# A change to a kernel

A Trainium2 kernel in Tile. Each change is traced through the code before it is run; then its result is given, and at the end why.

## The inputs

From the reference program:

~~~python
D_MODEL = 1024
BATCH = 1
SEQ = 512
DEPTH = 2
GRID_W = 64
CTX_LEN = 256
EPS = 1e-6
N_BRANCH = 4
BRANCH_W = D_MODEL // 2
CHUNK = GRID_W
CONV_W = 4
CONV_LEFT = 2
RG_W = BRANCH_W
RG_BLOCKS = 8
RG_BW = RG_W // RG_BLOCKS
RG_C = 8.0
GLA_H = 4
GLA_DK = BRANCH_W // (2 * GLA_H)
GLA_DV = BRANCH_W // GLA_H
GLA_RANK = 16
GLA_GATE_NORM = 16.0
HG_H = 4
HG_DK = 128
HG_DV = BRANCH_W // HG_H
ML_H = 4
ML_DK = BRANCH_W // ML_H
ML_DV = BRANCH_W // ML_H
N_GROUPS = 4
EXPERTS_PER_GROUP = 4
N_EXPERTS = N_GROUPS * EXPERTS_PER_GROUP
TOP_K = 2
D_EXPERT = D_MODEL // 2
MOE_BLOCK = 128
IN_WIDTH = sum(w for _, w in IN_PARTS)
kernel_name = 'hybrid_bidir_recurrent_hmoe_dit'
~~~

The reference program's inputs, by name, type and shape:

~~~text
x: float32 [1, 512, 1024]
c: float32 [1, 1024]
ctx: float32 [1, 256, 1024]
c_ctx: float32 [1024]
ada_w: float32 [2, 1024, 6144]
ada_b: float32 [2, 6144]
norm_mix_g: float32 [2, 1024]
norm_ffn_g: float32 [2, 1024]
w_in: float32 [2, 1024, 7216]
rg_conv_w: float32 [2, 4, 512]
rg_conv_b: float32 [2, 512]
rg_gate_w: float32 [2, 2, 2, 8, 64, 64]
rg_gate_b: float32 [2, 2, 2, 512]
rg_lambda: float32 [2, 2, 512]
gla_w_lr: float32 [2, 2, 16, 256]
gla_b_lr: float32 [2, 2, 256]
gla_norm_g: float32 [2, 128]
hgrn_lb_logits: float32 [2, 2, 512]
hgrn_norm_g: float32 [2, 128]
ml_conv_w: float32 [2, 4, 1024]
ml_conv_b: float32 [2, 1024]
ml_gate_b: float32 [2, 2, 2, 4]
ml_norm_g: float32 [2, 128]
w_branch: float32 [2, 4, 512, 1024]
w_merge: float32 [2, 1024, 4096]
b_merge: float32 [2, 4096]
w_out: float32 [2, 1024, 1024]
moe_w_group: float32 [2, 1024, 4]
moe_b_group: float32 [2, 4]
moe_w_expert: float32 [2, 1024, 16]
moe_b_expert: float32 [2, 16]
moe_w1: float32 [2, 16, 1024, 512]
moe_w3: float32 [2, 16, 1024, 512]
moe_w2: float32 [2, 16, 512, 1024]
final_norm_g: float32 [1024]
~~~

## The kernel

This version passes the check below. Parts that the changes do not touch are left out, as marked.

~~~python
from contextlib import ExitStack
import concourse.bass as bass
import concourse.tile as tile
from concourse import mybir
F32 = mybir.dt.float32
R32 = mybir.dt.float32r
BF16 = mybir.dt.bfloat16
I32 = mybir.dt.int32
AF = mybir.ActivationFunctionType
A = mybir.AluOpType
AX = mybir.AxisListType
PSUM = bass.MemoryType.PSUM
DRAM = bass.MemoryType.DRAM
ET = mybir.EngineType
D = 1024
KD = 8
NCTX = 256
NLAT = 512
TOK = NCTX + NLAT
NCH = TOK // 128
EPS = 1e-6
NE = 16
DE = 512
TW = 784
WT = 1024
OFF = {}
# ... lines 27 to 33 left out
PACK = (("norm_mix_g", 8), ("rg_conv_w", 16), ("rg_conv_b", 4), ("rg_gate_b", 16), ("rg_lambda", 8),
        ("gla_b_lr", 4), ("gla_norm_g", 1), ("hgrn_norm_g", 1), ("ml_norm_g", 1), ("ml_conv_w", 32),
        ("ml_conv_b", 8), ("norm_ffn_g", 8))
FFN_FIRST = False
class Carve:
    def __init__(self, k):
        self.k, self.cur, self.off = k, None, TW
    def tile(self, shape, dt=F32, name="", tag=None, bufs=1):
        n = 1
        for d in shape[1:]:
            n *= d
        w = n if dt != BF16 else (n + 1) // 2
        if self.off + w > TW:
            self.cur, self.off = self.k.t(), 0
        v = self.cur[: shape[0], self.off : self.off + w]
        self.off += w
        if dt != F32:
            v = v.bitcast(dt)[:, :n]
        if len(shape) == 3:
            v = v.rearrange("p (a b) -> p a b", b=shape[2])
        elif len(shape) == 4:
            v = v.rearrange("p (a b c) -> p a b c", b=shape[2], c=shape[3])
        return v
class Kern:
    def __init__(self, tc, ctx, ins, out):
# ... lines 59 to 64 left out
        self.V, self.S, self.G, self.T = nc.vector, nc.scalar, nc.gpsimd, nc.tensor
        self.cst = ctx.enter_context(tc.tile_pool(name="cst", bufs=1))
        self.wp = ctx.enter_context(tc.tile_pool(name="wp", bufs=1))
        self.dr = ctx.enter_context(tc.tile_pool(name="dr", bufs=1, space=DRAM))
        self.ps = ctx.enter_context(tc.tile_pool(name="ps", bufs=1, space=PSUM))
        self.n = 0
    def nm(self, s):
        self.n += 1
        return f"{s}{self.n}"
    def psum(self, tag):
        bufs = {"mm": 4, "sc": 2, "oo": 2}[tag]
        return self.ps.tile([128, 512], F32, name=self.nm(tag), tag=tag, bufs=bufs)
    def ct(self, shape, dt=F32, name="c"):
        return self.cst.tile(shape, dt, name=self.nm(name))
    def t(self):
        return self.mx.tile([128, TW], F32, name=self.nm("t"), tag="t", bufs=self.t_bufs)
    def tt(self):
        return self.t()[:, :TOK]
    def b24(self, dt=F32):
        return self.bp.tile([128, 8 * TOK], dt, name=self.nm("b"), tag="b24", bufs=3)
    def act(self, out, in_, func, scale=1.0, bias=0.0):
        if isinstance(bias, float) and bias not in (0.0, 1.0):
            bias = self.bias_col(bias)[: out.shape[0]]
        return self.S.activation(out, in_, func, bias=bias, scale=scale)
    def bias_col(self, v):
        if v not in self.bcols:
            c = self.ct([128, 1], name="bc")
            self.G.memset(c, v)
            self.bcols[v] = c
        return self.bcols[v]
    def consts(self):
        G, V = self.G, self.V
        self.bcols = {}
        self.ident = self.ct([128, 128], name="id")
        G.memset(self.ident, 1.0)
        G.affine_select(self.ident, self.ident, [[1, 128]], A.is_equal, 0.0, base=0, channel_multiplier=-1)
        ji = self.ct([128, 128], I32, name="ji")
        jj = self.ct([128, 128], I32, name="jj")
        G.iota(ji, [[1, 128]], base=0, channel_multiplier=0)
        G.iota(jj, [[0, 128]], base=0, channel_multiplier=1)
        V.tensor_tensor(ji, ji, jj, A.bitwise_xor)
        tmp = jj.bitcast(F32)
        self.lvl = {}
        for b in (8, 16, 32, 64):
# ... lines 109 to 111 left out
            V.tensor_tensor(m, m, tmp, A.mult)
            self.lvl[b] = m.bitcast(I32)
        self.dgm = {}
        for b in (8, 16):
            for d in (0, 1):
                m = self.ct([128, 128], name="dg")
                V.tensor_scalar(m, ji, float(b), None, A.is_lt)
                s = 1 if d == 0 else -1
                G.affine_select(m, m, [[s, 128]], A.is_ge, 0.0, base=0, channel_multiplier=-s)
                self.dgm[b, d] = m
        self.big = []
        for d in (0, 1):
            m = self.ct([128, 128], name="bg")
            G.memset(m, 0.0)
            s = 1 if d == 0 else -1
            G.affine_select(m, m, [[s, 128]], A.is_ge, 1e30, base=0, channel_multiplier=-s)
            self.big.append(m)
        self.mk = self.ct([128, TOK + 1], name="mk")
# ... lines 130 to 133 left out
        for d in (0, 1):
            m = self.ct([8, 1], name="sd")
            G.memset(m, 1.0)
            s = -1 if d == 0 else 1
            G.affine_select(m, m, [[0, 1]], A.is_ge, 0.0, base=3 if d == 0 else -4, channel_multiplier=s)
            self.seld.append(m)
    def params(self, l):
        ins, G, V, T = self.ins, self.nc.scalar if l == 0 else self.G, self.V, self.T
        rows = self.ct([128, 128], name="prow")
        P = {}
# ... lines 144 to 169 left out
        P = {k: cols[:, a : a + n] for k, (a, n) in P.items()}
# ... lines 171 to 222 left out
    def rsqrt(self, pool, x, n, scale):
        V = self.V
        w = pool.tile([128, 3, 24], F32, name=self.nm("rs"), tag="rs", bufs=3)
        a, y, z = w[:, 0, :n], w[:, 1, :n], w[:, 2, :n]
        V.tensor_scalar(a, x, scale, EPS, A.mult, A.add)
        V.tensor_scalar(y.bitcast(I32), a.bitcast(I32), 1, None, A.logical_shift_right)
        V.tensor_scalar(y.bitcast(I32), y.bitcast(I32), -1.0, float(0x5F3759DF), A.mult, A.add)
        for _ in range(3):
            V.scalar_tensor_tensor(z, y, -0.5, y, A.mult, A.mult)
            V.tensor_tensor(z, z, a, A.mult)
            V.scalar_tensor_tensor(y, z, 1.5, y, A.add, A.mult)
        return y
    def wt(self, dt=F32):
        return self.wp.tile([128, WT], dt, name=self.nm("w"), tag="w", bufs=9)
    def split(self, raw, eng=None):
        n = raw.shape[1]
        h = self.wt(R32)[:, :n]
        lo = self.wt(R32)[:, :n]
        self.S.copy(h, raw)
        (eng or self.V).tensor_tensor(lo, raw, h.bitcast(F32), A.subtract)
        return h, lo
    def wload(self, src, kt, nc_, eng=None):
        raw = self.wt()[:, : kt * nc_]
        (eng or self.nc.sync).dma_start(raw.rearrange("p (k n) -> p k n", n=nc_), src.rearrange("(k p) n -> p k n", p=128))
        h, lo = self.split(raw)
        return h.rearrange("p (k n) -> p k n", n=nc_), lo.rearrange("p (k n) -> p k n", n=nc_)
    def chunks(self, l):
        return ((0, 256), (256, 512)) if l == 0 else ((256, 512),)
    def proj(self, w, toks, kt=KD, x=None, M=128, c0=0):
        wh, wl = w
        xh, xl = x or self.u
        outs = [self.psum("mm")[:M, :n] for _, n in toks]
        for k in range(kt):
            for i, (a, b) in enumerate(((wh, xh), (wh, xl), (wl, xh))):
                for o, (t0, n) in zip(outs, toks):
                    self.T.matmul(o, a[:, k, c0 : c0 + M], b[:, k, t0 : t0 + n],
                                  start=(k == 0 and i == 0), stop=(k == kt - 1 and i == 2))
        return outs
    ALL = ((0, 256), (256, 512))
    def win(self, l, col, n=128):
        return self.ins["w_in"][l][:, col : col + n]
    def vproj(self, l, col, tiles, aug=False):
        w = [self.wload(self.ins["w_in"][l][512 * i : 512 * i + 512, col : col + 256], 4, 256) for i in (0, 1)]
        uh, ul = self.u
# ... lines 267 to 276 left out
    def evac(self, dst, outs, toks, func=AF.Copy, scale=1.0, bias=0.0, t0=0):
        for o, (a, n) in zip(outs, toks):
            self.act(dst[:, a - t0 : a - t0 + n], o, func, scale=scale, bias=bias)
    def ada_init(self):
        T, V = self.T, self.V
# ... lines 282 to 295 left out
        self.mod = [self.dr.tile([2, 6 * D], F32, name=f"mod{l}") for l in (0, 1)]
    def ada(self, l, P, groups, bias={}):
        for g in groups:
# ... lines 299 to 303 left out
            else:
                b = self.wp.tile([2, 512], F32, name=self.nm("ab"), tag="ab", bufs=2)
                self.G.dma_start(b, self.ins["ada_b"][l][sl].unsqueeze(0).to_broadcast([2, 512]))
            for q in range(4):
                raw = self.wt().rearrange("p (k n) -> p k n", n=512)
                self.nc.sync.dma_start(raw, self.ins["ada_w"][l][256 * q : 256 * q + 256, sl].rearrange("(k p) n -> p k n", p=128))
                for kk in range(2):
                    k = 2 * q + kk
                    self.T.matmul(ps, self.cc[:, k, :], raw[:, kk, :], start=k == 0, stop=k == 7)
            self.V.tensor_tensor(b, ps, b, A.add)
            if part in (0, 1, 3, 4):
# ... lines 315 to 325 left out
            if part == 4:
                gr = self.wp.tile([2, 512], F32, name=self.nm("ab"), tag="ab", bufs=2)
# ... lines 328 to 331 left out
    def modrow(self, dst, l, part, which):
        self.nc.sync.dma_start(dst, self.mod[l][which, part * D : part * D + D].unsqueeze(0).to_broadcast([128, D]))
    def norm_mix(self, l, pool, hget):
        V, S, G, T = self.V, self.S, self.G, self.T
        AB = self.AB[l]
        uh = self.b24(R32).rearrange("p (k t) -> p k t", t=TOK)
        ul = self.b24(R32).rearrange("p (k t) -> p k t", t=TOK)
        st = pool.tile([128, NCH], F32, name=self.nm("ss"), tag="ss", bufs=1)
        for c in range(0, NCH, 2):
            w = 1 if c < 2 else 0
            hs = []
            for j in (c, c + 1):
                h = hget(j)
                junk = pool.tile([128, D], BF16, name=self.nm("jk"), tag="jk", bufs=1)
                S.activation(junk, h, AF.Square, accum_out=st[:, j : j + 1])
                rs = self.rsqrt(pool, st[:, j : j + 1], 1, 1.0 / D)
                S.activation(h, h, AF.Copy, scale=rs)
                hs.append(h)
            ts = slice(c * 128, c * 128 + 256)
            for a in range(0, KD, 2):
                pt = self.psum("mm")
                for i in (0, 1):
                    for j in (0, 1):
                        T.transpose(pt[:, i * 256 + j * 128 : i * 256 + j * 128 + 128], hs[j][:, (a + i) * 128 : (a + i + 1) * 128], self.ident)
                u = pool.tile([128, 512], F32, name=self.nm("u"), tag="g", bufs=3)
                for i in (0, 1):
# ... lines 358 to 367 left out
    def yout(self, y, src, i):
        self.G.dma_start(y[i], src)
    def newy(self, l, br):
        n = TOK - self.chunks(l)[0][0]
        return self.dr.tile([4, 128, n], F32, name=f"y{l}{br}")
    def yload(self, l, y):
        t0 = self.chunks(l)[0][0]
        n = TOK - t0
        v = self.b24(R32).rearrange("p (a k t) -> p a k t", a=2, t=TOK)
        for i in range(4):
            for a, m in self.chunks(l):
                tm = self.mt()[:, :m]
                self.nc.sync.dma_start(tm, y[i][:, a - t0 : a - t0 + m])
                h = v[:, 0, i, a : a + m]
                self.S.copy(h, tm)
                self.V.tensor_tensor(v[:, 1, i, a : a + m], tm, h.bitcast(F32), A.subtract)
        return v[:, 0], v[:, 1]
    def mt(self):
        return self.mx.tile([128, 512], F32, name=self.nm("mt"), tag="mt", bufs=5)
    def rg(self, l, P):
        V, S, G, T = self.V, self.S, self.G, self.T
# ... lines 389 to 419 left out
        def second(f, bd, xb, z):
# ... lines 421 to 423 left out
            for d in (0, 1):
                th = []
                for g in (0, 1):
                    tg = next(pool8)
                    i = (2 * d + g) * 4 + f
                    for a, nn in self.ALL:
                        ps = self.psum("mm")[:, :nn]
                        T.matmul(ps, bd[:, 2 * d + g], xb[:, a : a + nn], start=True, stop=True)
                        self.act(tg[:, a : a + nn], ps, AF.Tanh, scale=0.5, bias=P["hgate_b"][:, i : i + 1])
                    th.append(tg)
# ... lines 434 to 468 left out
    def groups(self, l):
        return ((0, 3), (3, 3)) if l == 0 else ((2, 4),)
    def gscan(self, l, q, kk, cc, sg, bd, heads, vs):
        V, S, G, T = self.V, self.S, self.G, self.T
        ch3 = lambda x: x.rearrange("p (c i) -> p c i", i=128)
        t0 = 0 if l == 0 else 256
        grp = self.groups(l)
        sts = []
        for d in (0, 1):
# ... lines 478 to 483 left out
            dec = self.mx.tile([128, NCH], F32, name=self.nm("dc"), tag="dc", bufs=4)
# ... lines 485 to 493 left out
            for i in range(5):
                c, nx = order[i], order[i + 1]
                ps = self.psum("sc")
                for p0, K, h in heads:
                    T.matmul(ps[p0 : p0 + K, :128], kt[:, c * 128 + p0 : c * 128 + p0 + K], vs[h][:, c * 128 : c * 128 + 128],
                             start=True, stop=True)
                if i == 0:
                    S.copy(st[:, nx * 128 : nx * 128 + 128], ps[:, :128])
# ... lines 502 to 506 left out
        def prod(kx, qx):
            res = []
            for hi, (p0, K, h) in enumerate(heads):
                for c0, n in grp:
                    ps = self.psum("sc")
                    for j in range(n):
                        s = slice((c0 + j) * 128, (c0 + j) * 128 + 128)
                        T.matmul(ps[:, j * 128 : j * 128 + 128], kx[p0 : p0 + K, s], qx[p0 : p0 + K, s], start=True, stop=True)
                    yield hi, c0, n, ch3(ps[:, : n * 128])
        for d in (0, 1):
            B = bd // 2
            w = lambda x: x[:, t0:].rearrange("p (n i) -> p n i", i=bd)
            nb = (TOK - t0) // bd
            x1, x2 = self.tt(), self.tt()
# ... lines 521 to 536 left out
        B = bd
        while B <= 64:
            w = lambda x: x[:, t0:].rearrange("p (n s i) -> p n s i", s=2, i=B)
            nb = (TOK - t0) // (2 * B)
            x1, x2 = self.tt(), self.tt()
# ... lines 542 to 566 left out
        for hi, (p0, K, h) in enumerate(heads):
            o = self.tt()
            os.append(o)
            for c0, n in grp:
                ps = self.psum("oo")
                for j in range(n):
# ... lines 573 to 575 left out
                    rest = [d for d in (0, 1) if c != (0, 1)[d]]
                    T.matmul(po, ss[hi][:, s], vs[h][:, s], start=True, stop=not rest)
                    for d in rest:
                        T.matmul(po, qe[d][p0 : p0 + K, s], sts[d][p0 : p0 + K, s], start=False, stop=d == rest[-1])
                S.copy(o[:, c0 * 128 : (c0 + n) * 128], ps[:, : n * 128])
        return os
    def gate(self, l, gate_col, sig):
        V = self.V
# ... lines 584 to 595 left out
    def finish(self, l, o, hg, gt, y, i):
        V, S, G, T = self.V, self.S, self.G, self.T
# ... lines 598 to 604 left out
        ss = self.mx.tile([128, NCH], F32, name=self.nm("fs"), tag="fs", bufs=2)
# ... lines 606 to 616 left out
    def cumsum(self, dst, src, d, rows=128):
        mk = self.mk[:rows]
        if d == 0:
            self.V.tensor_tensor_scan(dst, mk[:, 0:TOK], src, 0.0, A.mult, A.add)
        else:
            self.V.tensor_tensor_scan(dst[:, ::-1], mk[:, TOK:0:-1], src[:, ::-1], 0.0, A.mult, A.add)
    def small_in(self, l, P):
        V, S, G, T = self.V, self.S, self.G, self.T
        raw = self.wt()
        rv = raw.rearrange("p (k n) -> p k n", n=128)
        G.memset(raw, 0.0)
        for k in range(KD):
            pass
        w = self.ins["w_in"][l]
        tmp = self.mx.tile([128, KD, 16], F32, name=self.nm("tif"), tag="tif", bufs=1)
        self.nc.sync.dma_start(tmp, w[:, OFF["ml_if"] : OFF["ml_if"] + 16].rearrange("(k p) n -> p k n", p=128))
        self.nc.sync.dma_start(rv[:, :, 0:32], w[:, OFF["gla_lr"] : OFF["gla_lr"] + 32].rearrange("(k p) n -> p k n", p=128))
        tv = tmp.rearrange("p k (d g h) -> p k d g h", d=2, g=2)
        for g, base in ((0, 32), (1, 64)):
            for d in (0, 1):
                V.tensor_copy(rv[:, :, base + 4 * d : base + 4 * d + 4], tv[:, :, d, g])
        h, lo = self.split(raw)
        o = self.proj((h.rearrange("p (k n) -> p k n", n=128), lo.rearrange("p (k n) -> p k n", n=128)), self.ALL)
# ... lines 640 to 642 left out
        rp = self.mx
        row = lambda nm: self.tt()[:8]
# ... lines 645 to 662 left out
        mp = self.mx.tile([8, 2, NCH], F32, name=self.nm("mp"), tag="mp", bufs=1)
# ... lines 664 to 673 left out
        rt = self.tt()[:40]
# ... lines 675 to 681 left out
        dm = self.dr.tile([2, 8, TOK], F32, name=f"mlr{l}")
# ... lines 683 to 687 left out
        col = self.mx.tile([128, NCH, 40], F32, name=self.nm("colt"), tag="colt", bufs=1)
        V.tensor_copy(col.rearrange("p c i -> p (c i)"), pt[:, : NCH * 40])
        return lr, col, dm
    def gla(self, l, P, lr):
        V, S, G, T = self.V, self.S, self.G, self.T
# ... lines 693 to 697 left out
        for p in (0, 1):
# ... lines 699 to 705 left out
            for d in (0, 1):
                r, e = self.tt(), self.tt()
                i = 2 * d + p
                for a, n in self.ALL:
                    ps = self.psum("mm")[:, :n]
                    T.matmul(ps, wl[:, d, 128 * p : 128 * p + 128], lr[:, a : a + n], start=True, stop=True)
                    self.act(r[:, a : a + n], ps, AF.Relu, scale=-1.0, bias=P["ngla_b"][:, i : i + 1])
                    self.act(e[:, a : a + n], ps, AF.Abs, bias=P["gla_b_lr"][:, i : i + 1])
# ... lines 714 to 718 left out
            for d in (0, 1):
                V.scalar_tensor_tensor(rr[d], rr[d], 150.0, ee[d], A.min, A.add)
                self.cumsum(ee[d], rr[d], d)
                cc.append(ee[d])
            gt = [self.gate(l, OFF["gla_g"] + 128 * (2 * p + j), False) for j in (0, 1)]
            os = self.gscan(l, q, (k, k), cc, -1.0 / 16.0, 16, ((0, 64, 0), (64, 64, 1)), vs)
            for j in (0, 1):
                self.finish(l, os[j], P["hgla_norm_g"], gt[j], y, 2 * p + j)
            yield y
    def hgrn(self, l, P):
        V, S, G, T = self.V, self.S, self.G, self.T
        y = self.newy(l, 2)
        vs = {}
        for h in range(4):
# ... lines 733 to 756 left out
            for d in (0, 1):
# ... lines 758 to 761 left out
                cc.append(c)
            gt = self.gate(l, OFF["hg_g"] + 128 * h, False)
            (o,) = self.gscan(l, q, kk, cc, 1.0, 8, ((0, 128, h),), vs)
            self.finish(l, o, P["hhgrn_norm_g"], gt, y, h)
            yield y
    def mlstm(self, l, P, col, dm):
        V, S, G, T = self.V, self.S, self.G, self.T
        y = self.newy(l, 3)
        cw, cbias = P["ml_conv_w"], P["ml_conv_b"]
        W = 129
# ... lines 772 to 774 left out
        for h in range(4):
            if h % 2 == 0:
                vs = {}
                for j in (h, h + 1):
                    vs[j] = self.t()[:, : NCH * W]
                    G.memset(vs[j].rearrange("p (c i) -> p c i", i=W)[:, :, 128:129], 1.0)
                self.vproj(l, OFF["ml_v"] + 128 * h, [vs[h], vs[h + 1]], aug=True)
            v = vs[h]
            qk = []
# ... lines 784 to 809 left out
            q, k = qk
            gt = self.gate(l, OFF["ml_o"] + 128 * h, True)
            es, kts, wis = [], [], []
            for d in (0, 1):
# ... lines 814 to 835 left out
            for d in (0, 1):
                st = self.t()[:, : NCH * W]
                order = ((0, 1, 2, 3, 4, 5), (1, 0, 5, 4, 3, 2))[d]
                for i in range(5):
                    c, nx = order[i], order[i + 1]
                    ps = self.psum("sc")[:, :W]
                    T.matmul(ps, kts[d][:, c * 128 : c * 128 + 128], v[:, c * W : c * W + W], start=True, stop=True)
                    dst = st[:, nx * W : nx * W + W]
                    if i == 0:
# ... lines 845 to 851 left out
            for c0, n in grp:
                ps = self.psum("sc")[:, : n * 128]
                for j in range(n):
                    s = slice((c0 + j) * 128, (c0 + j) * 128 + 128)
                    T.matmul(ps[:, j * 128 : j * 128 + 128], k[:, s], q[:, s], start=True, stop=True)
                for d in (0, 1):
                    s = slice(c0 * 128, (c0 + n) * 128)
                    V.tensor_tensor(es[d][:, s], es[d][:, s], ps, A.mult)
            for c0, n in grp:
                for d in (0, 1):
                    po = self.psum("oo")[:, : n * W]
                    for j in range(n):
# ... lines 864 to 866 left out
                        pc = po[:, j * W : j * W + W]
                        T.matmul(pc, es[d][:, s], v[:, c * W : c * W + W], start=True, stop=first)
                        if not first:
                            T.matmul(pc, wis[d][:, s], sts[d][:, c * W : c * W + W], start=False, stop=True)
                    dn = self.mx.tile([128, 4], F32, name=self.nm("dn"), tag="dn", bufs=3)[:, :n]
                    p3 = po.rearrange("p (c i) -> p c i", i=W)
# ... lines 873 to 884 left out
    def merge(self, l, P, br, y, acd, fin):
        V, S, G = self.V, self.S, self.G
# ... lines 887 to 889 left out
        for nt in range(8):
# ... lines 891 to 910 left out
    def outproj(self, l, P, fin, hsrc, hm):
        V, S, G, T = self.V, self.S, self.G, self.T
        c0 = self.chunks(l)[0][0] // 128
        nt = NCH - c0
        ws = (0, 1) if l == 0 else (0,)
        ah = self.b24(R32).rearrange("p (k t) -> p k t", t=TOK)
        al = self.b24(R32).rearrange("p (k t) -> p k t", t=TOK)
        H = self.b24().rearrange("p (c d) -> p c d", d=D)
        for k in range(KD):
# ... lines 920 to 928 left out
        wrs = self.t()[:, :320].rearrange("p (w k n) -> p w k n", w=2, n=20)
        for w in ws:
            V.tensor_tensor(wrs[:, w], wr, self.AF[l][:, w, 0].unsqueeze(2).to_broadcast([128, KD, 20]), A.mult)
        pk = self.psum("sc")
        for w in ws:
            for k in range(KD):
                T.matmul(pk[:, 20 * w : 20 * w + 20], self.AF[l][:, w, 1, k : k + 1].to_broadcast([128, 128]), wr[:, k],
                         start=k == 0, stop=k == KD - 1)
        kc = self.rt.tile([128, 2, 20], F32, name=self.nm("kc"), tag="kc", bufs=1)
        for w in ws:
            V.tensor_tensor(kc[:, w], pk[:, 20 * w : 20 * w + 20], P["moeb"], A.add)
        st = self.rt.tile([128, NCH, 4], F32, name=self.nm("s2"), tag="s2", bufs=1)
        pls = [self.psum("oo")[:20, :n] for _, n in self.chunks(l)]
        jk = self.t()[:, :256]
        for cg in range(4):
            s = slice(256 * cg, 256 * cg + 256)
            g1 = self.t()[:, :512].rearrange("p (w n) -> p w n", w=2)
            for w in ws:
                self.nc.sync.dma_start(g1[:, w], self.mod[l][w, 2 * D + 256 * cg : 2 * D + 256 * cg + 256].unsqueeze(0).to_broadcast([128, 256]))
            w = [self.wload(self.ins["w_out"][l][512 * i : 512 * i + 512, s], 4, 256) for i in (0, 1)]
# ... lines 949 to 975 left out
        rs = self.rt.tile([128, NCH], F32, name=self.nm("rsf"), tag="rsf", bufs=1)
# ... lines 977 to 979 left out
        lg = self.rt.tile([128, nt, 20], F32, name=self.nm("lg"), tag="lg", bufs=1)
# ... lines 981 to 987 left out
    def ffn_rows(self, l):
        rows = {}
        for w in (0, 1) if l == 0 else (0,):
            for part in (4, 3):
                for h in (0, 1):
                    r = self.t()[:, :512]
                    c = part * D + 512 * h
                    self.nc.sync.dma_start(r, self.mod[l][w, c : c + 512].unsqueeze(0).to_broadcast([128, 512]))
                    rows[w, part, h] = r
        return rows
    def norm_ffn(self, l, H, rs, u2d, rows):
        V, G = self.V, self.G
        c0 = self.chunks(l)[0][0] // 128
        for j in range(NCH - c0):
            c = c0 + j
            w = 1 if c < 2 else 0
            u2 = self.wt()
            for h in (0, 1):
                s = slice(512 * h, 512 * h + 512)
                V.scalar_tensor_tensor(u2[:, s], H[:, c, s], rs[:, j : j + 1], rows[w, 4, h], A.mult, A.mult)
                (V if j % 3 == 0 else G).tensor_tensor(u2[:, s], u2[:, s], rows[w, 3, h], A.add)
            self.nc.sync.dma_start(u2d[j * 128 : j * 128 + 128, :], u2)
    def first_max(self, rp, x, nt):
        V = self.V
        m = rp.tile([128, nt], F32, name=self.nm("fm"))
        V.tensor_reduce(m, x, AX.X, A.max)
        oh = rp.tile([128, nt, 4], F32, name=self.nm("oh"))
        V.tensor_tensor(oh, x, m.unsqueeze(2).to_broadcast([128, nt, 4]), A.is_equal)
        V.tensor_tensor(oh, oh, self.w4.unsqueeze(1).to_broadcast([128, nt, 4]), A.mult)
        k = rp.tile([128, nt], F32, name=self.nm("fk"))
        V.tensor_reduce(k, oh, AX.X, A.max)
        V.tensor_tensor(oh, oh, k.unsqueeze(2).to_broadcast([128, nt, 4]), A.is_equal)
        return m, oh
    def route(self, l, lg):
        V, S, G, T = self.V, self.S, self.G, self.T
        rp = Carve(self)
        nt = NCH - self.chunks(l)[0][0] // 128
        base = self.chunks(l)[0][0]
        NS = 2 if l == 0 else 0
        NO = 12 if l == 0 else 8
        NB = NE + NS + NO
        n2 = 2 * nt
        io = dict(allow_small_or_imprecise_dtypes=True)
        self.w4 = rp.tile([128, 4], F32, name=self.nm("w4"))
        G.iota(self.w4, [[-1, 4]], base=4, channel_multiplier=0, **io)
        one = rp.tile([128, 128], BF16, name=self.nm("one"))
        G.memset(one, 1.0)
        ls = rp.tile([128, 128], BF16, name=self.nm("ls"))
        G.affine_select(ls, one, [[1, 128]], A.is_gt, 0.0, base=0, channel_multiplier=-1)
        eid = rp.tile([128, 16], F32, name=self.nm("eid"))
        G.iota(eid, [[1, 16]], base=0, channel_multiplier=0, **io)
        ir = rp.tile([128, 128], F32, name=self.nm("ir"))
        G.iota(ir, [[1, 128]], base=0, channel_multiplier=0, **io)
        val = rp.tile([128, 2, n2], F32, name=self.nm("val"))
        for c in (0, 1):
            G.iota(val[:, 0, c * nt : c * nt + nt], [[128, nt]], base=0, channel_multiplier=1, **io)
        onesr = rp.tile([128, 16], F32, name=self.nm("onr"))
        V.memset(onesr, 1.0)
        gmax, ohg = self.first_max(rp, lg[:, :, 0:4], nt)
        t44 = rp.tile([128, nt, 4, 4], F32, name=self.nm("t44"))
        V.tensor_tensor(t44, lg[:, :, 4:20].rearrange("p j (g e) -> p j g e", e=4), ohg.unsqueeze(3).to_broadcast([128, nt, 4, 4]), A.mult)
        ein = rp.tile([128, nt, 4], F32, name=self.nm("ein"))
        V.tensor_reduce(ein, t44.rearrange("p j g e -> p j e g"), AX.X, A.add)
        m1, oh1 = self.first_max(rp, ein, nt)
        e2 = rp.tile([128, nt, 4], F32, name=self.nm("e2"))
        V.scalar_tensor_tensor(e2, oh1, -1e30, ein, A.mult, A.add)
        m2, oh2 = self.first_max(rp, e2, nt)
        OH = rp.tile([128, 2, nt, 16], F32, name=self.nm("OH"))
# ... lines 1056 to 1058 left out
        O = rp.tile([128, nt, 16], BF16, name=self.nm("O"))
        V.tensor_tensor(O, OH[:, 0], OH[:, 1], A.add)
        of = O.rearrange("p c i -> p (c i)")
# ... lines 1062 to 1064 left out
        pr = self.psum("oo")[:, : nt * 16]
        T.matmul(pr, ls, of, start=True, stop=nt == 1)
        for j in range(1, nt):
            T.matmul(pr[:, j * 16 :], one, of[:, : (nt - j) * 16], start=False, stop=j == nt - 1)
        ci = rp.tile([128, 16], I32, name=self.nm("ci"))
        V.tensor_scalar(ci, pc, -1.0, None, A.add)
        ov = rp.tile([128, 16], I32, name=self.nm("ov"))
        V.tensor_scalar(ov, ci, 7, None, A.arith_shift_right)
        ri = rp.tile([128, nt * 16], I32, name=self.nm("ri"))
        V.tensor_copy(ri, pr)
        bi_ = rp.tile([128, nt * 16], I32, name=self.nm("bi"))
# ... lines 1076 to 1079 left out
        ovf = rp.tile([128, 16], F32, name=self.nm("ovf"))
        if NS:
            c2 = rp.tile([128, 16], F32, name=self.nm("c2"))
# ... lines 1083 to 1085 left out
            cmp = rp.tile([128, 16, 16], F32, name=self.nm("cmp"))
            V.tensor_tensor(cmp, c2.unsqueeze(2).to_broadcast([128, 16, 16]), c2.unsqueeze(1).to_broadcast([128, 16, 16]), A.is_gt)
            pos = rp.tile([128, 16], F32, name=self.nm("pos"))
            V.tensor_reduce(pos, cmp, AX.X, A.add)
            top = rp.tile([128, 16], F32, name=self.nm("top"))
            V.tensor_scalar(top, pos, 13.5, None, A.is_gt)
            V.tensor_tensor(ovf, ov, top, A.subtract)
            V.tensor_scalar(ovf, ovf, 0.0, None, A.max)
        else:
            pos = eid
            V.tensor_scalar(ovf, ov, 0.0, None, A.max)
        inc = rp.tile([128, 16], F32, name=self.nm("inc"))
        V.tensor_tensor_scan(inc, onesr, ovf, 0.0, A.mult, A.add)
        exc = rp.tile([128, 16], F32, name=self.nm("exc"))
        V.tensor_tensor(exc, inc, ovf, A.subtract)
        bc = lambda x: x.unsqueeze(1).to_broadcast([128, nt, 16])
        df = rp.tile([128, 16], F32, name=self.nm("df"))
        V.scalar_tensor_tensor(df, exc, NE + NS - 1.0, pos, A.add, A.subtract)
        if NS:
            V.tensor_tensor(df, df, top, A.subtract)
        sb = rp.tile([128, nt, 16], F32, name=self.nm("sb"))
        V.tensor_tensor(sb, blk, bc(df), A.add)
        V.scalar_tensor_tensor(sb, blk, 0.0, sb, A.is_gt, A.mult)
        if NS:
            t4 = rp.tile([128, nt, 16], F32, name=self.nm("t4"))
            V.scalar_tensor_tensor(t4, blk, 1.0, bc(top), A.is_equal, A.mult)
            t5 = rp.tile([128, nt, 16], F32, name=self.nm("t5"))
# ... lines 1113 to 1116 left out
        bk = rp.tile([128, n2], F32, name=self.nm("bk"))
        rr = rp.tile([128, n2], F32, name=self.nm("rr"))
        t6 = rp.tile([128, n2, 16], F32, name=self.nm("t6"))
        b4 = lambda x: x.unsqueeze(1).to_broadcast([128, 2, nt, 16])
        for x, dst in ((sb, bk), (rm, rr)):
            V.tensor_tensor(t6.rearrange("p (c j) e -> p c j e", c=2), OH, b4(x), A.mult)
            V.tensor_reduce(dst, t6, AX.X, A.add)
        o1 = []
        for c in (0, 1):
            o = rp.tile([128, nt, 128], F32, name=self.nm("o1"))
            V.tensor_tensor(o, ir.unsqueeze(1).to_broadcast([128, nt, 128]), rr[:, c * nt : c * nt + nt].unsqueeze(2).to_broadcast([128, nt, 128]), A.is_equal)
            o1 += [o[:, j] for j in range(nt)]
        o2 = [rp.tile([128, n2, NB], F32, name=self.nm("o2")) for _ in range(3)]
        V.tensor_tensor(o2[2], ir[:, :NB].unsqueeze(1).to_broadcast([128, n2, NB]), bk.unsqueeze(2).to_broadcast([128, n2, NB]), A.is_equal)
        V.tensor_tensor(o2[0], o2[2], val[:, 0].unsqueeze(2).to_broadcast([128, n2, NB]), A.mult)
        ti = self.rt.tile([128, NB], I32, name=self.nm("ti"))
        ws = self.rt.tile([128, NB], F32, name=self.nm("ws"))
        def table(i, dst):
            pk = self.psum("oo")[:, :NB]
            for q in range(n2):
                T.matmul(pk, o1[q], o2[i][:, q], start=q == 0, stop=q == n2 - 1)
            V.tensor_copy(dst, pk)
        table(0, ti)
        slot = self.rt.tile([128, 2, nt], I32, name=self.nm("slot"))
        V.scalar_tensor_tensor(slot.rearrange("p c j -> p (c j)"), bk, 128.0, rr, A.mult, A.add)
        pe = None
        if NS:
            pq = rp.tile([1, 16, 16], F32, name=self.nm("pq"))
            V.tensor_tensor(pq, pos[0:1].unsqueeze(1).to_broadcast([1, 16, 16]), eid[0:1].unsqueeze(2).to_broadcast([1, 16, 16]), A.is_equal)
            V.tensor_tensor(pq, pq, eid[0:1].unsqueeze(1).to_broadcast([1, 16, 16]), A.mult)
            pf = rp.tile([1, 16], F32, name=self.nm("pf"))
            V.tensor_reduce(pf, pq, AX.X, A.add)
            pe = self.rt.tile([1, 16], I32, name=self.nm("pe"))
            V.tensor_copy(pe, pf)
        ex = rp.tile([128, nt, 4], F32, name=self.nm("ex"))
        V.tensor_tensor(ex, lg[:, :, 0:4], gmax.unsqueeze(2).to_broadcast([128, nt, 4]), A.subtract)
        S.activation(ex, ex, AF.Exp)
        pg = rp.tile([128, nt], F32, name=self.nm("pg"))
        V.tensor_reduce(pg, ex, AX.X, A.add)
        V.reciprocal(pg, pg)
        V.tensor_tensor(m2, m2, m1, A.subtract)
        S.activation(m2, m2, AF.Exp)
        V.tensor_scalar(m1, m2, 1.0, None, A.add)
        V.reciprocal(m1, m1)
        V.tensor_tensor(val[:, 1, :nt], m1, pg, A.mult)
        V.tensor_tensor(val[:, 1, nt:], val[:, 1, :nt], m2, A.mult)
        V.tensor_tensor(o2[1], o2[2], val[:, 1].unsqueeze(2).to_broadcast([128, n2, NB]), A.mult)
        table(1, ws)
        bi = rp.tile([1, 16], F32, name=self.nm("bi"))
        eo = rp.tile([1, NO + 1], F32, name=self.nm("eo"))
        V.memset(eo, 0.0)
        g1 = rp.tile([1, 16], F32, name=self.nm("g1"))
        for b in range(NO):
            V.tensor_scalar(bi, exc[0:1], float(b), None, A.is_le)
            V.scalar_tensor_tensor(g1, inc[0:1], float(b), bi, A.is_gt, A.mult)
            V.tensor_tensor(g1, g1, eid[0:1], A.mult)
            V.tensor_reduce(eo[:, b : b + 1], g1, AX.X, A.add)
        V.tensor_copy(eo[:, NO : NO + 1], inc[0:1, 15:16])
        ei = self.rt.tile([1, NO + 1], I32, name=self.nm("ei"))
        V.tensor_copy(ei, eo)
        return dict(ws=ws, slot=slot, ti=ti, ei=ei, pe=pe, nt=nt, NO=NO, NS=NS, base=base)
    def half(self):
        self.hi += 1
        if self.hi % 4 == 3:
            return self.hp.tile([128, 8 * TOK], F32, name=self.nm("hx"), tag="hx", bufs=1)
        return self.b24()
    def eload(self, l, e):
        ins = self.ins
        if isinstance(e, int):
            w1, w3, w2 = ins["moe_w1"][l, e], ins["moe_w3"][l, e], ins["moe_w2"][l, e]
        else:
            w1, w3, w2 = (ins[k][l, bass.ds(e, 1)].rearrange("o a b -> (o a) b") for k in ("moe_w1", "moe_w3", "moe_w2"))
        hs = []
        w2 = w2.rearrange("(p k) n -> p k n", k=4)
        for i, w in enumerate((w1, w3)):
            h = self.half()
            self.nc.sync.dma_start(h[:, :4096].rearrange("p (k n) -> p k n", n=512), w.rearrange("(p k) n -> p k n", k=8))
            self.nc.sync.dma_start(h[:, 4096:].rearrange("p (k n) -> p k n", n=1024), w2[:, 2 * i : 2 * i + 2])
            hs.append(h)
        return hs
    def resident(self, hs):
        def get(i):
            m, q = (i // 4, i % 4) if i < 8 else ((i - 8) // 2, 4 + i % 2)
            self.sp += 1
            return self.split(hs[m][:, q * WT : q * WT + WT], eng=self.G if self.sp % 3 == 0 else self.V)
        return get
    def streamed(self, l, e):
        ws = [self.ins[k][l, bass.ds(e, 1)].rearrange("o a b -> (o a) b") for k in ("moe_w1", "moe_w3", "moe_w2")]
        def get(i):
            raw = self.wt()
            if i < 8:
                src = ws[i // 4].rearrange("(p k) n -> p k n", k=8)[:, 2 * (i % 4) : 2 * (i % 4) + 2]
            else:
                src = ws[2].rearrange("(p k) n -> p k n", k=4)[:, i - 8 : i - 7]
            self.nc.sync.dma_start(raw.rearrange("p (k n) -> p k n", n=src.shape[2]), src)
            return self.split(raw)
        return get
    def xprep(self, idx, u2d):
        V, S, T = self.V, self.S, self.T
        mp = self.mp
        x = mp.tile([128, D], F32, name=self.nm("x"), tag="x", bufs=2)
        self.G.indirect_dma_start(out=x, out_offset=None, in_=u2d, in_offset=bass.IndirectOffsetOnAxis(ap=idx, axis=0))
        xh = mp.tile([128, KD, 128], R32, name=self.nm("xh"), tag="xh", bufs=2)
        xl = mp.tile([128, KD, 128], R32, name=self.nm("xl"), tag="xl", bufs=2)
        xv = x.rearrange("t (p k) -> t k p", k=KD)
        for a in (0, 1):
            pt = self.psum("sc")
            for j in range(4):
                T.transpose(pt[:, j * 128 : j * 128 + 128], xv[:, 4 * a + j], self.ident)
            dh = xh[:, 4 * a : 4 * a + 4].rearrange("p k t -> p (k t)")
            S.copy(dh, pt)
            V.tensor_tensor(xl[:, 4 * a : 4 * a + 4].rearrange("p k t -> p (k t)"), pt, dh.bitcast(F32), A.subtract)
        return xh, xl
    def mlp(self, xs, wcol, get, ydst):
        V, S, T = self.V, self.S, self.T
        mp = self.mp
        xh, xl = xs
        hp = []
        for m in (0, 1):
            ps = self.psum("mm")
            for q in range(4):
                wh, wl = (z.rearrange("p (k n) -> p k n", n=512) for z in get(4 * m + q))
                for kk in range(2):
                    k = 2 * q + kk
                    for i, (a, b) in enumerate(((xh, wh), (xl, wh), (xh, wl))):
                        T.matmul(ps, a[:, k], b[:, kk], start=(k == 0 and i == 0), stop=(k == 7 and i == 2))
            hp.append(ps)
        g = mp.tile([128, 512], F32, name=self.nm("g"), tag="g", bufs=3)
        S.activation(g, hp[0], AF.Tanh, scale=0.5)
        V.scalar_tensor_tensor(g, g, 1.0, hp[0], A.add, A.mult)
        V.scalar_tensor_tensor(g, g, 0.5, hp[1], A.mult, A.mult)
        pt = self.psum("sc")
        gv = g.rearrange("t (p k) -> t k p", k=4)
        for j in range(4):
            T.transpose(pt[:, j * 128 : j * 128 + 128], gv[:, j], self.ident)
        hh = mp.tile([128, 4, 128], R32, name=self.nm("hh"), tag="hh", bufs=2)
        hl = mp.tile([128, 4, 128], R32, name=self.nm("hl"), tag="hl", bufs=2)
        f = lambda z: z.rearrange("p k t -> p (k t)")
        S.copy(f(hh), pt)
        V.tensor_tensor(f(hl), pt, f(hh).bitcast(F32), A.subtract)
        py = [self.psum("oo"), self.psum("oo")]
        for k in range(4):
            wh, wl = get(8 + k)
            for i, (a, b) in enumerate(((hh, wh), (hl, wh), (hh, wl))):
                for e in (0, 1):
                    T.matmul(py[e], a[:, k], b[:, 512 * e : 512 * e + 512], start=(k == 0 and i == 0), stop=(k == 3 and i == 2))
        yo = mp.tile([128, D], F32, name=self.nm("yo"), tag="yo", bufs=2)
        for e in (0, 1):
            s = slice(512 * e, 512 * e + 512)
            if self.g2 is None:
                S.activation(yo[:, s], py[e], AF.Copy, scale=wcol)
            else:
                V.scalar_tensor_tensor(yo[:, s], py[e], wcol, self.g2[:, s], A.mult, A.mult)
        self.nc.scalar.dma_start(ydst, yo)
    def moe(self, l, rt, pre, u2d, yd):
        tc, nc = self.tc, self.nc
        NS, NO, ei, ti, ws = rt["NS"], rt["NO"], rt["ei"], rt["ti"], rt["ws"]
        row = lambda b: yd[128 * b : 128 * b + 128, :]
        self.g2 = None
        if l == 1:
            self.g2 = self.mp.tile([128, D], F32, name="g2l")
            self.modrow(self.g2, l, 5, 0)
        xs = self.xprep(ti[:, 0:1], u2d)
        nov = nc.values_load(ei[:, NO : NO + 1], min_val=0, max_val=NO)
        with tc.If(nov > 0):
            with tc.For_i(0, nov, 1) as b:
                eb = nc.values_load(ei[:, bass.ds(b, 1)], engines=[ET.SP], min_val=0, max_val=NE - 1)
                ix = self.mp.tile([128, 1], I32, name=self.nm("ix"), tag="ix", bufs=1)
                wx = self.mp.tile([128, 1], F32, name=self.nm("wx"), tag="wx", bufs=1)
                self.V.tensor_copy(ix, ti[:, bass.ds(b + (NE + NS), 1)])
                self.V.tensor_copy(wx, ws[:, bass.ds(b + (NE + NS), 1)])
                self.mlp(self.xprep(ix, u2d), wx, self.streamed(l, eb), yd[bass.ds(128 * (b + (NE + NS)), 128), :])
        for s in range(NE):
            if s < len(pre):
                hs = pre[s]
            elif NS and s > 1:
                hs = self.eload(l, nc.values_load(rt["pe"][:, s : s + 1], engines=[ET.SP], min_val=0, max_val=NE - 1))
            else:
                hs = self.eload(l, s)
            for b in (s, s + NS) if s >= NE - NS and NS else (s,):
                x = xs if b == 0 else self.xprep(ti[:, b : b + 1], u2d)
                self.mlp(x, ws[:, b : b + 1], self.resident(hs), row(b))
    def combine(self, l, rt, yd, hm, pool):
        V, S, G = self.V, self.S, self.G
        c0 = rt["base"] // 128
        g2 = {}
        for w in (0, 1) if l == 0 else ():
            g2[w] = self.wt()
            self.modrow(g2[w], l, 5, w)
        H = self.b24().rearrange("p (c d) -> p c d", d=D)
        for j in range(rt["nt"]):
            self.nc.sync.dma_start(H[:, j], hm[(c0 + j) * 128 : (c0 + j) * 128 + 128, :])
        def get(j):
            ys = []
            for k in (0, 1):
                yt = pool.tile([128, D], F32, name=self.nm("yt"), tag=("x", "yo")[k], bufs=2)
                G.indirect_dma_start(out=yt, out_offset=None, in_=yd,
                                     in_offset=bass.IndirectOffsetOnAxis(ap=rt["slot"][:, k, j : j + 1], axis=0))
                ys.append(yt)
            h = H[:, j]
            if l == 0:
                V.tensor_tensor(ys[1], ys[1], ys[0], A.add)
                G.tensor_tensor(ys[1], ys[1], g2[1 if c0 + j < 2 else 0], A.mult)
            else:
                (G if j % 2 else V).tensor_tensor(ys[1], ys[1], ys[0], A.add)
            V.tensor_tensor(h, h, ys[1], A.add)
            return h
        return get
    def run(self):
        tc, ins = self.tc, self.ins
        self.hi = self.sp = 0
        self.rt = self.ctx.enter_context(tc.tile_pool(name="rt", bufs=1))
        self.bp = self.ctx.enter_context(tc.tile_pool(name="bp", bufs=1))
        self.consts()
        P = [None, None]
        u2d = [self.dr.tile([n, D], F32, name=f"u2d{l}") for l, n in enumerate((TOK, NLAT))]
        hm = [self.dr.tile([TOK, D], F32, name=f"hm{l}") for l in (0, 1)]
        h1 = self.dr.tile([TOK, D], F32, name="h1")
        yd = [self.dr.tile([128 * n, D], F32, name=f"yd{l}") for l, n in enumerate((NE + 14, NE + 8))]
        def hsrc(c, dst):
            src = ins["ctx"][0][c * 128 : c * 128 + 128] if c < 2 else ins["x"][0][(c - 2) * 128 : (c - 1) * 128]
            self.nc.scalar.dma_start(dst, src)
        def hsrc1(c, dst):
            self.nc.scalar.dma_start(dst, h1[c * 128 : c * 128 + 128, :])
        with tc.tile_pool(name="np", bufs=1) as pool:
            self.ada_init()
            bias = {}
            for g in range(4):
                bias[g] = pool.tile([2, 512], F32, name=f"ab{g}")
                self.nc.scalar.dma_start(bias[g], ins["ada_b"][0][g * 512 : g * 512 + 512].unsqueeze(0).to_broadcast([2, 512]))
            P[0] = self.params(0)
            X = self.b24().rearrange("p (c d) -> p c d", d=D)
            for c in range(NCH):
                hsrc(c, X[:, c])
            self.ada(0, P[0], range(0, 4), bias)
            self.norm_mix(0, pool, lambda c: X[:, c])
        for l in (0, 1):
            with tc.tile_pool(name=f"mx{l}", bufs=1) as self.mx:
                self.t_bufs = 21
                n = TOK - self.chunks(l)[0][0]
                acd = [self.dr.tile([8, 128, n], F32, name=f"ac{l}{i}") for i in range(3)]
# ... lines 1358 to 1364 left out
                if l == 0:
                    self.ada(1, P[1], range(0, 4))
                a, b = (NE + 2, NE + 14) if l == 0 else (NE, NE + 8)
                for br, gen in ((1, self.gla(l, P[l], lr)), (2, self.hgrn(l, P[l])), (3, self.mlstm(l, P[l], col, dm))):
                    mg = self.merge(l, P[l], br - 1, y, acd, fin)
# ... lines 1370 to 1373 left out
                    if br == 1:
                        zt = self.t()[:, :256]
                        self.G.memset(zt, 0.0)
                        self.G.dma_start(yd[l][128 * a : 128 * b, :].rearrange("(p n) (q d) -> p (n q) d", p=128, d=256),
                                         zt.unsqueeze(1).to_broadcast([128, (b - a) * 4, 256]))
                list(self.merge(l, P[l], 3, y, acd, fin))
                rows = self.ffn_rows(l)
                H, rs, lg = self.outproj(l, P[l], fin, hsrc if l == 0 else hsrc1, hm[l])
                self.hi = 0
                pre = [self.eload(l, 0)]
                if FFN_FIRST:
                    self.norm_ffn(l, H, rs, u2d[l], rows)
                rt = self.route(l, lg)
                if not FFN_FIRST:
                    self.norm_ffn(l, H, rs, u2d[l], rows)
            with tc.tile_pool(name=f"hp{l}", bufs=1) as self.hp:
                pre.append(self.eload(l, 1))
                with tc.tile_pool(name=f"mp{l}", bufs=1) as self.mp:
                    self.moe(l, rt, pre, u2d[l], yd[l])
                    get = self.combine(l, rt, yd[l], hm[l], self.mp)
                    if l == 0:
                        def hget(c):
                            h = get(c)
                            self.nc.sync.dma_start(h1[c * 128 : c * 128 + 128, :], h)
                            return h
                        self.norm_mix(1, self.mp, hget)
                    else:
                        fg = self.mp.tile([128, D], F32, name="fg", tag="xl", bufs=2)
                        self.nc.sync.dma_start(fg, ins["final_norm_g"].unsqueeze(0).to_broadcast([128, D]))
                        ss = self.mp.tile([128, 4], F32, name="fss")
                        for j in range(4):
                            h = get(j)
                            jk = self.mp.tile([128, D], BF16, name=self.nm("jk"), tag="jk", bufs=1)
                            self.S.activation(jk, h, AF.Square, accum_out=ss[:, j : j + 1])
                            rs = self.rsqrt(self.mp, ss[:, j : j + 1], 1, 1.0 / D)
                            self.V.scalar_tensor_tensor(h, h, rs, fg, A.mult, A.mult)
                            self.nc.sync.dma_start(self.out[0][j * 128 : j * 128 + 128, :], h)
def kernel(**inputs):
    import numpy as np
    import concourse.bacc as bacc
    from concourse.bass_utils import run_bass_kernel_spmd
    arrs = {k: np.ascontiguousarray(v) for k, v in inputs.items()}
    nc = bacc.Bacc("TRN2", target_bir_lowering=False, num_devices=1)
    ins = {k: nc.dram_tensor(f"in_{k}", v.shape, mybir.dt.from_np(v.dtype), kind="ExternalInput").ap() for k, v in arrs.items()}
    out = nc.dram_tensor("out_y", (1, NLAT, D), F32, kind="ExternalOutput").ap()
    with tile.TileContext(nc) as tc, ExitStack() as ctx:
        Kern(tc, ctx, ins, out).run()
    r = run_bass_kernel_spmd(nc, [{f"in_{k}": v for k, v in arrs.items()}], core_ids=[0])
    return r.results[0]["out_y"]
~~~

## The check

Each version is built for the chip and then run in the instruction-level simulator with its race detector on. The run must end, and the outputs must be finite and agree with the reference within bounds. A version can fail by a data race, a semaphore race, a deadlock, NaN or inf, wrong values, a read of memory that it has not written, or a refusal by the build. The simulator fills memory that was never written with NaN and refuses most reads of bytes that still belong to an earlier tile. Tile gives a tile its slot at its first write; tiles of one tag take their slots in the order in which the code first writes them, while other ready work may be reordered; a deadlock over slots is found when the kernel is built.

## Change 1, to the kernel above

~~~diff
--- before.py
+++ after.py
@@ -234,10 +234,11 @@
         return y
     def wt(self, dt=F32):
         return self.wp.tile([128, WT], dt, name=self.nm("w"), tag="w", bufs=9)
-    def split(self, raw, eng=None):
+    def split(self, raw, eng=None, tile=None):
         n = raw.shape[1]
-        h = self.wt(R32)[:, :n]
-        lo = self.wt(R32)[:, :n]
+        tile = tile or (lambda: self.wt(R32))
+        h = tile()[:, :n]
+        lo = tile()[:, :n]
         self.S.copy(h, raw)
         (eng or self.V).tensor_tensor(lo, raw, h.bitcast(F32), A.subtract)
         return h, lo
@@ -1096,6 +1097,8 @@
             V.tensor_scalar(ovf, ov, 0.0, None, A.max)
         inc = rp.tile([128, 16], F32, name=self.nm("inc"))
         V.tensor_tensor_scan(inc, onesr, ovf, 0.0, A.mult, A.add)
+        nv = self.rt.tile([1, 1], I32, name=self.nm("nv"))
+        V.tensor_copy(nv, inc[0:1, 15:16])
         exc = rp.tile([128, 16], F32, name=self.nm("exc"))
         V.tensor_tensor(exc, inc, ovf, A.subtract)
         bc = lambda x: x.unsqueeze(1).to_broadcast([128, nt, 16])
@@ -1163,7 +1166,7 @@
         V.tensor_tensor(o2[1], o2[2], val[:, 1].unsqueeze(2).to_broadcast([128, n2, NB]), A.mult)
         table(1, ws)
         bi = rp.tile([1, 16], F32, name=self.nm("bi"))
-        eo = rp.tile([1, NO + 1], F32, name=self.nm("eo"))
+        eo = rp.tile([1, NO], F32, name=self.nm("eo"))
         V.memset(eo, 0.0)
         g1 = rp.tile([1, 16], F32, name=self.nm("g1"))
         for b in range(NO):
@@ -1171,10 +1174,9 @@
             V.scalar_tensor_tensor(g1, inc[0:1], float(b), bi, A.is_gt, A.mult)
             V.tensor_tensor(g1, g1, eid[0:1], A.mult)
             V.tensor_reduce(eo[:, b : b + 1], g1, AX.X, A.add)
-        V.tensor_copy(eo[:, NO : NO + 1], inc[0:1, 15:16])
-        ei = self.rt.tile([1, NO + 1], I32, name=self.nm("ei"))
+        ei = self.rt.tile([1, NO], I32, name=self.nm("ei"))
         V.tensor_copy(ei, eo)
-        return dict(ws=ws, slot=slot, ti=ti, ei=ei, pe=pe, nt=nt, NO=NO, NS=NS, base=base)
+        return dict(ws=ws, slot=slot, ti=ti, ei=ei, nv=nv, pe=pe, nt=nt, NO=NO, NS=NS, base=base)
     def half(self):
         self.hi += 1
         if self.hi % 4 == 3:
@@ -1194,8 +1196,10 @@
             self.nc.sync.dma_start(h[:, 4096:].rearrange("p (k n) -> p k n", n=1024), w2[:, 2 * i : 2 * i + 2])
             hs.append(h)
         return hs
-    def resident(self, hs):
+    def resident(self, hs, done={}):
         def get(i):
+            if i in done:
+                return done[i]
             m, q = (i // 4, i % 4) if i < 8 else ((i - 8) // 2, 4 + i % 2)
             self.sp += 1
             return self.split(hs[m][:, q * WT : q * WT + WT], eng=self.G if self.sp % 3 == 0 else self.V)
@@ -1211,10 +1215,10 @@
             self.nc.sync.dma_start(raw.rearrange("p (k n) -> p k n", n=src.shape[2]), src)
             return self.split(raw)
         return get
-    def xprep(self, idx, u2d):
+    def xprep(self, idx, u2d, early=False):
         V, S, T = self.V, self.S, self.T
         mp = self.mp
-        x = mp.tile([128, D], F32, name=self.nm("x"), tag="x", bufs=2)
+        x = self.wt() if early else mp.tile([128, D], F32, name=self.nm("x"), tag="x", bufs=2)
         self.G.indirect_dma_start(out=x, out_offset=None, in_=u2d, in_offset=bass.IndirectOffsetOnAxis(ap=idx, axis=0))
         xh = mp.tile([128, KD, 128], R32, name=self.nm("xh"), tag="xh", bufs=2)
         xl = mp.tile([128, KD, 128], R32, name=self.nm("xl"), tag="xl", bufs=2)
@@ -1276,8 +1280,9 @@
         if l == 1:
             self.g2 = self.mp.tile([128, D], F32, name="g2l")
             self.modrow(self.g2, l, 5, 0)
-        xs = self.xprep(ti[:, 0:1], u2d)
-        nov = nc.values_load(ei[:, NO : NO + 1], min_val=0, max_val=NO)
+        xs = self.xprep(ti[:, 0:1], u2d, True)
+        done = {0: self.split(pre[0][0][:, :WT], tile=lambda: self.mp.tile([128, WT], R32, name=self.nm("x"), tag="x", bufs=2))}
+        nov = nc.values_load(rt["nv"], min_val=0, max_val=NO)
         with tc.If(nov > 0):
             with tc.For_i(0, nov, 1) as b:
                 eb = nc.values_load(ei[:, bass.ds(b, 1)], engines=[ET.SP], min_val=0, max_val=NE - 1)
@@ -1285,7 +1290,7 @@
                 wx = self.mp.tile([128, 1], F32, name=self.nm("wx"), tag="wx", bufs=1)
                 self.V.tensor_copy(ix, ti[:, bass.ds(b + (NE + NS), 1)])
                 self.V.tensor_copy(wx, ws[:, bass.ds(b + (NE + NS), 1)])
-                self.mlp(self.xprep(ix, u2d), wx, self.streamed(l, eb), yd[bass.ds(128 * (b + (NE + NS)), 128), :])
+                self.mlp(self.xprep(ix, u2d, True), wx, self.streamed(l, eb), yd[bass.ds(128 * (b + (NE + NS)), 128), :])
         for s in range(NE):
             if s < len(pre):
                 hs = pre[s]
@@ -1295,7 +1300,7 @@
                 hs = self.eload(l, s)
             for b in (s, s + NS) if s >= NE - NS and NS else (s,):
                 x = xs if b == 0 else self.xprep(ti[:, b : b + 1], u2d)
-                self.mlp(x, ws[:, b : b + 1], self.resident(hs), row(b))
+                self.mlp(x, ws[:, b : b + 1], self.resident(hs, done if b == 0 else {}), row(b))
     def combine(self, l, rt, yd, hm, pool):
         V, S, G = self.V, self.S, self.G
         c0 = rt["base"] // 128
~~~

### Trace

**Step 1. The hunks in order.**
- `split` gains `tile=None`. The default `lambda: self.wt(R32)` still draws two tiles of tag "w" (9 slots).
- `route` adds `nv`, a [1,1] I32 tile in pool `rt`, copied from `inc[0:1, 15:16]`.
- `eo` and `ei` shrink from NO+1 to NO columns. The copy of the total into column NO is removed, and the returned dict gains `nv`.
- `resident` gains `done={}`, consulted by index before splitting.
- `xprep` gains `early`. When set, `x` is a `wt` tile and not an `mp` tile of tag "x".
- `moe`: `xs` is early, `done[0]` is split into two `mp` tiles of tag "x" (2 slots), `nov` comes from `nv`, the loop's `xprep` is early, and `done` is passed for b == 0.

**Step 2. `split` itself.** The parameter `tile` hides the imported module of that name, but only inside `split`, whose body never uses the module. Other callers (`wload`, `small_in`, `streamed`, `resident`) pass no `tile`, so `h` then `lo` come from `wt` in the same order as before. Nothing changes for them.

**Step 3. Who writes `nv`, and is it the right number?** `V.tensor_tensor_scan(inc, ...)` fills `inc`, and the next line copies its column 15, partition 0, into `nv`. This is a Vector read straight after a Vector write. The Trainium skill's VectorE page warns that the engine's drain does not make such a read safe without a semaphore. Both accesses are to Tile tiles, so the dependency is recorded and a wait is generated. The operand is one fp32 SBUF element cast to I32, the same kind of cast that `V.tensor_copy(ei, eo)` makes. Values are small non-negative integers, hence exact. `inc` is not rewritten between the scan and the old place of the copy, so the count equals the old `ei[:, NO]`.

**Step 4. Does anything still read column NO of `ei`?** The printed readers of `ei` are `nov`, now from `nv`, and `ei[:, bass.ds(b, 1)]` in the loop. With l = 0, NO = 12 and b runs 0 to at most 11; with l = 1, NO = 8 and b is at most 7. Could a bound check take b as high as NO? The same loop indexes `ti[:, bass.ds(b + (NE + NS), 1)]`, where `ti` has NB = NE + NS + NO columns: at l = 0, 30 columns with last legal b = 11. `yd` has 30 blocks there, and 24 at l = 1. These demand the same limit as the shrunk `ei`, so the index is inside. All NO columns of `eo` are first cleared by `V.memset(eo, 0.0)` and then written one by one.

**Step 5. Does `nov` now get ahead of `ei`?** Yes: the load of `nov` no longer implies that `ei` is complete. The loop's load on SP reads `ei`, which Vector writes after the eo rounds. The tile dependency is now its own, from `V.tensor_copy(ei, eo)` to the load in the loop. No hand-written wait was removed with the old column; Tile issues waits for tile accesses, and `ei` lives in `rt`, which stays open. The order stands without help from `nov`.

**Step 6. Carved space.** `eo` is one word narrower, so Carve's `off` after it falls by 0 or 1 and no extra tag "t" tile arises. `g1` is still 16 words. In `rt`, 4 bytes of `nv` before padding per layer, against 4 fewer in each `ei`: growth is tiny. The full sum includes left-out tiles and cannot be formed. Tag "x" stays at 4096 B per slot, since WT = D = 1024 and R32 is four bytes wide.

**Step 7. Is `done[0]` the correct weight piece?** `pre[0]` is the list returned by `eload(l, 0)`; element 0 holds w1 in its first 4096 columns. In the old path `get(0)` gives m = 0, q = 0, thus `hs[0][:, 0:1024]`, exactly `pre[0][0][:, :WT]`. `mlp` asks for 4·0+0 = 0 once, in the first trip, and unpacks two tensors by `rearrange`; `done[0]` is a pair (h, lo) of [128,1024] R32. Index 1 is not in `done` and splits as before, as does the last, 11. For b = 1 and later, an empty dict is passed; nobody mutates the shared default. `sp` is bumped once less per layer, which only moves the V/G choice of later splits. Both engines work on SBUF operands there, so that is legal.

**Step 8. Do the two "x" slots jam?** `h` takes one slot at `S.copy`, `lo` the other at the subtract. Both stay live across the If until the three matmuls per kk (six in all) of mlp 0's first q. Does any tile of tag "x" want a slot before that? `xs` is early, thus from "w". The loop's `xprep(ix, u2d, True)` likewise. For s = 0, `x = xs`, with no call. The next "x" tile is `xprep(ti[:, 1:2], u2d)` at s = 1, after `mlp` for b = 0 in code. It waits on matmuls that need nothing from it. Later experts rotate two slots as before, and `combine` comes afterwards. Had the loop kept tag "x", its tile would have waited on matmuls behind the loop; the `early` argument at that call closes this.

**Step 9. Does tag "w" jam?** Before `xs`, `norm_ffn` uses "w" for each `u2`, freed by its store into `u2d`. The gather for `xs` depends on those stores and on `ti`, whose computation in printed `route` uses no "w" tile. Its `x` is freed by eight transposes into tag "sc", so it is not live in the loop. One loop trip takes one `x`, then 12 gets of raw, h and lo. The transposes of `x` precede the first matmul and depend on none of those gets; 9 slots hold one x plus two full gets (7). Middle and last gets reuse slots freed by previous matmuls. No circular wait appears.

**Step 10. Tags "xh"/"xl" and b24.** `xs` holds one of two slots across the loop, and the loop body uses the other, as before. `pre[0][0]` gets one early reader; its later pieces are still read in mlp 0, so the slot is released at the same point and never overwritten beneath the split. Vector's subtract reads `h` written by ScalarE; both are tile accesses and so ordered. No PSUM tile changes.

**Step 11. Operand form.** `values_load` now gets the whole tile where it had a slice. Tiles are passed whole, and take `.rearrange` directly, elsewhere in printed code. The shape is [1,1], as the old slice.

**Step 12. Forecast.** No fault survived. The riskiest new access is the pair in tag "x" held across the If and loop, closed by `self.mlp(self.xprep(ix, u2d, True), ...)`, which keeps the loop out of that tag. The next is the loop's read of `ei`, closed by its own tile dependency. A pass is expected, with some doubt left for builder behaviour around the loop.

Verdict before the run: it passes the check (chance of passing: 89 in 100).

### Result

The version passed the check.

## Why change 1 passed

A near version deadlocked:

~~~text
DeadlockException: Deadlock detected!
Tile ab2817_16461 (needed by I-16462, InstDMACopy from kernel.py::306) is waiting for a slot of tag 'ab' of pool 'wp' (bufs=2); all of that tag's slots are held by ab2774_16253, ab2780_16274.
Tile w1914_12291 (needed by I-12264, BassTileConditionalBlock from kernel.py::1286) is waiting for a slot of tag 'w' of pool 'wp' (bufs=9); only 4 of that tag's slots are held (by w1908_12242, w1909_12243, w1910_12246, w1911_12247), but this control-flow block can't start until as many are free as its body uses.
If the tiles on a line above must be live at the same time, raise bufs= for their tag or give some of them another tag.
[cut]
~~~

From that version to this one (the hunks that bear on the fault; one other is left out):

~~~diff
--- before.py
+++ after.py
@@ -235,8 +235,9 @@
     def wt(self, dt=F32):
         return self.wp.tile([128, WT], dt, name=self.nm("w"), tag="w", bufs=9)
-    def split(self, raw, eng=None):
+    def split(self, raw, eng=None, tile=None):
         n = raw.shape[1]
-        h = self.wt(R32)[:, :n]
-        lo = self.wt(R32)[:, :n]
+        tile = tile or (lambda: self.wt(R32))
+        h = tile()[:, :n]
+        lo = tile()[:, :n]
         self.S.copy(h, raw)
         (eng or self.V).tensor_tensor(lo, raw, h.bitcast(F32), A.subtract)
@@ -1215,8 +1216,8 @@
             return self.split(raw)
         return get
-    def xprep(self, idx, u2d):
+    def xprep(self, idx, u2d, early=False):
         V, S, T = self.V, self.S, self.T
         mp = self.mp
-        x = self.wt()
+        x = self.wt() if early else mp.tile([128, D], F32, name=self.nm("x"), tag="x", bufs=2)
         self.G.indirect_dma_start(out=x, out_offset=None, in_=u2d, in_offset=bass.IndirectOffsetOnAxis(ap=idx, axis=0))
         xh = mp.tile([128, KD, 128], R32, name=self.nm("xh"), tag="xh", bufs=2)
@@ -1280,7 +1281,6 @@
             self.g2 = self.mp.tile([128, D], F32, name="g2l")
             self.modrow(self.g2, l, 5, 0)
-        xs = self.xprep(ti[:, 0:1], u2d)
-        get = self.resident(pre[0])
-        done = {i: get(i) for i in range(2)}
+        xs = self.xprep(ti[:, 0:1], u2d, True)
+        done = {0: self.split(pre[0][0][:, :WT], tile=lambda: self.mp.tile([128, WT], R32, name=self.nm("x"), tag="x", bufs=2))}
         nov = nc.values_load(rt["nv"], min_val=0, max_val=NO)
         with tc.If(nov > 0):
@@ -1291,5 +1291,5 @@
                 self.V.tensor_copy(ix, ti[:, bass.ds(b + (NE + NS), 1)])
                 self.V.tensor_copy(wx, ws[:, bass.ds(b + (NE + NS), 1)])
-                self.mlp(self.xprep(ix, u2d), wx, self.streamed(l, eb), yd[bass.ds(128 * (b + (NE + NS)), 128), :])
+                self.mlp(self.xprep(ix, u2d, True), wx, self.streamed(l, eb), yd[bass.ds(128 * (b + (NE + NS)), 128), :])
         for s in range(NE):
             if s < len(pre):
~~~

The easiest place to break is the slot count at `with tc.If(nov > 0)`, because `done` is made before the block and consumed only after it, in `mlp` for b == 0.

The near version made `done = {i: get(i) for i in range(2)}`. Each `get` ran `split`, which took two tiles of tag "w", so w1908 to w1911 stayed held across the block. The message gives the deciding rule: a control-flow block cannot start until as many slots are free as its body uses. Nine less four leaves five. One trip takes one `x` and 12 gets of raw, `h` and `lo`: 37 "w" tiles. The body's exact demand is not printed, but the message shows that five did not suffice. The holders are freed only by matmuls that come after the block. The message's 'ab' line is likely a knock-on.

Here `done = {0: self.split(pre[0][0][:, :WT], tile=lambda: ...` puts the pair in both "x" slots, so it holds no "w". The `x` of `xs` is a "w" tile, but its eight transposes free it before the block. The body must then stay out of "x", and `self.mlp(self.xprep(ix, u2d, True), ...)` does that. Without `True` it would want an "x" slot while both are held (not run).

On a chip. No chip run of this version is shown, and a pass in the simulator leaves that open.

The trace in hindsight. The forecast was right. Step 8 decided it: the pair sits in both "x" slots across the block and the loop's early `xprep` keeps out of that tag. Step 9 adds that the `x` of `xs` is "not live in the loop". Its sum, one `x` plus two gets making 7, is right, but it argues by rotation inside the loop; the message's stricter rule, free slots before the block starts, is not stated there. The pass settles that doubt, and step 12's about the builder around the loop, for the simulator's build. Steps 3 and 5 rest on Tile ordering tile accesses, and step 6 forms no full space sum because of left-out tiles.

To carry over. When a tile made before a Tile control-flow block is consumed after it, count the slots of its tag left free against what the block's body draws from that tag, and check that the body does not draw on a tag whose slots are all held.
